# A change to a kernel

A Trainium2 kernel in Tile. Each change is traced through the code before it is run; then its result is given, and at the end why.

## The inputs

From the reference program:

~~~python
D_MODEL = 1024
BATCH = 1
SEQ = 512
DEPTH = 1
CHUNK = 64
Q_BLOCK = 128
NORM_EPS = 1e-5
POOL_WIDTH = D_MODEL // 2
POOL_WINDOWS = (2, 4, 8, 16)
POOL_GROUPS = len(POOL_WINDOWS)
POOL_GROUP_DIM = POOL_WIDTH // POOL_GROUPS
DIFF_HEADS = 4
DIFF_HEAD_DIM = 64
DIFF_V_DIM = 2 * DIFF_HEAD_DIM
DIFF_WIDTH = DIFF_HEADS * DIFF_V_DIM
QK_WIDTH = DIFF_HEADS * 2 * DIFF_HEAD_DIM
MIX_WIDTH = POOL_WIDTH + DIFF_WIDTH
IN_WIDTH = POOL_WIDTH + 2 * QK_WIDTH + DIFF_WIDTH
ROT_DIM = DIFF_HEAD_DIM // 4
ROPE_THETA = 500000.0
MEM_LEN = 256
X_HEADS = 4
X_HEAD_DIM = D_MODEL // X_HEADS
N_EXPERTS = 32
TOP_K = 4
D_EXPERT = D_MODEL
SWIGLU_ALPHA = 1.702
SWIGLU_LIMIT = 7.0
EXPERT_BLOCK = 128
HEAD_DIM = 64
RWKV_HEADS = 12
RWKV_WIDTH = RWKV_HEADS * HEAD_DIM
DECAY_LORA = 64
ICLR_LORA = 64
GATE_LORA = 128
ATTN_GROUPS = ((128, 1), (512, 4), (2048, 16))
HEADS_PER_GROUP = 4
ATTN_HEADS = HEADS_PER_GROUP * len(ATTN_GROUPS)
ATTN_WIDTH = ATTN_HEADS * HEAD_DIM
ATTN_BLOCK = 128
def setup_inputs(seed=0):
    out = dict(first_inputs(seed))
    for name, value in second_inputs(seed + 1).items():
        if name != "x":
            out[name + "_2"] = value
    return out
def setup_inputs(seed=0):
    import zlib
    import numpy as np
    out = dict(_drawn_inputs(seed))
    spreads = {}
    factors = {'lambda_k2': 5.774,
     'xattn_norm_g': 8.0,
     'mem_norm_g': 6.171,
     'b_gu': 32.221,
     'b_down': 35.615,
     'g_post_mix_2': 3.784,
     'w2_2': 8.0,
     'lnx_w_2': 4.282,
     'lnx_b_2': 8.0,
     'g_pre_ffn_2': 2.891,
     'g_post_ffn_2': 3.934,
     'ffn_norm_g': 4.378,
     'b_router': 6.622}
    for name, (base, spread) in spreads.items():
        noise = np.random.default_rng([zlib.crc32(name.encode()), seed]).standard_normal(out[name].shape)
        drawn = base * np.exp(spread * noise) if base else spread * noise
        out[name] = __import__('jax').numpy.asarray(drawn.astype(out[name].dtype))
    for name, factor in factors.items():
        out[name] = (out[name] * factor).astype(out[name].dtype)
    return out
~~~

## The kernel

This version passes the check below. Parts that the changes do not touch are left out, as marked.

~~~python
import math
from contextlib import ExitStack
import ml_dtypes
import numpy as np
import concourse.bass as bass
import concourse.tile as tile
from concourse import mybir
from concourse.masks import make_identity
F32 = mybir.dt.float32
F32R = mybir.dt.float32r
BF16 = mybir.dt.bfloat16
I32 = mybir.dt.int32
# ... lines 13 to 18 left out
S = 512
D = 1024
NT = 4
KD = 8
# ... lines 23 to 55 left out
def _consts():
# ... lines 57 to 70 left out
    ang = np.arange(S, dtype=np.float32)[:, None] * inv2[None]
# ... lines 72 to 104 left out
def pack(i):
# ... lines 106 to 149 left out
    o["w_fi"] = np.ascontiguousarray(w.transpose(3, 2, 1, 0, 4)).reshape(44, 128, 1024)
# ... lines 151 to 155 left out
class Fill:
# ... lines 157 to 160 left out
    def __call__(self, us):
        self.debt += us
        while self.debt > 0 and self.gens:
            try:
                self.debt -= next(self.gens[0])
# ... lines 166 to 169 left out
    def flush(self):
        while self.gens:
            self(1e6)
        self.debt = 0.0
def run(gen):
    for _ in gen:
        pass
class K:
    def __init__(self, tc, I, out, ctx):
        self.tc, self.nc, self.I, self.out, self.ctx = tc, tc.nc, I, out, ctx
# ... lines 180 to 189 left out
        self.active = []
# ... lines 191 to 200 left out
        return self.psp.tile([128, 512], F32, tag="ps", name="ps")
# ... lines 202 to 230 left out
    def weights(self, aps, n=None, ahead=1):
        q, i = [], 0
        for j in range(len(aps)):
            while i < len(aps) and i <= j + ahead:
# ... lines 235 to 245 left out
    def start(self, gen):
        self.active.append(gen)
        self.advance(gen)
    def advance(self, gen):
        try:
            next(gen)
        except StopIteration:
            self.active.remove(gen)
    def step(self, youngest=False):
        for gen in self.active[::-1] if youngest else list(self.active):
            self.advance(gen)
    def drain(self, youngest=False):
        while self.active:
            self.step(youngest)
# ... lines 260 to 263 left out
        nc.tensor.matmul(ps, ah, bh, start=first, stop=False)
        nc.tensor.matmul(ps, ah, bl, start=False, stop=False)
        nc.tensor.matmul(ps, al, bh, start=False, stop=last)
    def gemm_T(self, wchunks, x, kk, ntok, evac, width=128, ahead=1, lead=()):
        n, hf = kk * width, ntok // 2
        ws = self.weights(wchunks, n, ahead)
        def product(w, ps, f, ts):
            us = 6 * (ts.stop - ts.start) / 2400
            for k in range(kk):
                c = slice(k * width + f * 128, k * width + f * 128 + 128)
                self.mm3(ps[:, ts], (w[0][:, c], w[1][:, c]), (x[0](k)[:, ts], x[1](k)[:, ts]), k == 0, k == kk - 1)
                if k % 2 == 1 and k < kk - 1:
                    yield us
            return us
        first = [(w, self.bank()) for w in lead]
        for w, ps in first:
            yield (yield from product(w, ps, 0, slice(0, hf)))
        for j in range(len(lead) + len(wchunks) * width // 128):
            f, ts = j % (width // 128), slice(0, ntok)
            if first:
                (w, ps), ts = first.pop(0), slice(hf, ntok)
            else:
                w, ps = next(ws) if f == 0 else w, self.bank()
            us = yield from product(w, ps, f, ts)
            self.run_later()
            evac(j, ps[:, :ntok])
            yield us
    def gemm_N(self, wchunks, x, ntt, evac, n=512, kk=2, tail=1, ahead=1):
# ... lines 292 to 310 left out
        for tt in range(ntt):
# ... lines 312 to 314 left out
            self.step()
            evac(tt, pss[tt][:, :n])
# ... lines 317 to 393 left out
    def add_res(self, tt, ps, c0, n=512):
        x = self.xres[:, tt, c0:c0 + n]
        self.nc.vector.tensor_tensor(out=x, in0=x, in1=ps, op=ALU.add)
    def phase1(self):
        nc, tc, I = self.nc, self.tc, self.I
# ... lines 399 to 406 left out
        for tt in range(NT):
            self.start(self.norm(self.x_halves(tt), tt, 1e-5, ev))
            self.step()
        wpool = self.t("wpool")
        def pool_evac(g, ps):
            u = hp.tile([128, 16 + S], F32, tag="pu", name="pu", bufs=2)
# ... lines 413 to 415 left out
            lead = 16
            for st in range(g + 1):
                sh = 1 << st
                nx = hp.tile([128, 16 + S], F32, tag="pw", name="pw", bufs=2)
                lead = lead - sh
                nc.vector.tensor_tensor(out=nx[:, 16 - lead:], in0=cur[:, 16 - lead:],
                                        in1=cur[:, 16 - lead - sh:16 + S - sh], op=ALU.add)
# ... lines 423 to 437 left out
        g = self.gemm_T([I["w_pin"][j] for j in range(4)], h, KD, S, pool_evac)
        self.drain()
        next(g)
        nc.scalar.dma_start(out=wpool, in_=I["w_pool"])
        run(g)
# ... lines 443 to 469 left out
        def qkv(j, dst):
            run(self.gemm_N([I["w_qkv"][j, c] for c in range(4)], h, NT, lambda tt, ps: nc.scalar.copy(dst[tt], ps)))
# ... lines 472 to 505 left out
        self.drain()
        self.ckT = [self.t("ckT") for _ in range(4)]
        self.cv = [[self.t("cv") for _ in range(2)] for _ in range(2)]
        def kv():
            yield from self.gemm_T([I["w_ck"][j] for j in range(8)], m, KD, M,
# ... lines 511 to 618 left out
        lead = [self.weight(I["w_cq"][j], pool=hp) for j in range(2)]
# ... lines 620 to 623 left out
        run(self.gemm_N([I["w_out"][1, c] for c in range(4)], mix, NT, last, tail=3))
        self.drain()
        return cx, ox, c3, h, lead
# ... lines 627 to 650 left out
    def phase2(self, cx, ox, c3, h, lead):
        nc, I = self.nc, self.I
# ... lines 653 to 659 left out
        def evac(j, ps):
            qT[j] = self.t("cqT")
            nc.scalar.mul(qT[j], ps, 1.0 / 16)
        qgen = self.gemm_T([I["w_cq"][j] for j in range(2, 8)], h, KD, S, evac, lead=lead)
# ... lines 664 to 721 left out
        run(self.gemm_N([I["w_co"][1, c] for c in range(4)], o, NT, lambda tt, ps: self.start(self.route(tt, ps)), tail=3))
        self.drain(True)
        cx.close()
        self.route_end()
    def route_begin(self):
        nc, I = self.nc, self.I
# ... lines 728 to 761 left out
        self.h3d = self.dp.tile([S, D], F32, name="h3d")
# ... lines 763 to 767 left out
    def route(self, tt, ps):
# ... lines 769 to 786 left out
        for k in range(KD):
            nc.tensor.matmul(pl, xT[k // 4][:, (k % 4) * 128:(k % 4) * 128 + 128], r["wr"][:, k, :], start=k == 0, stop=k == KD - 1)
# ... lines 789 to 848 left out
    def gather(self, e):
        self.nc.gpsimd.indirect_dma_start(
            out=self.xg[e % 3], out_offset=None, in_=self.h3d[:, :],
            in_offset=bass.IndirectOffsetOnAxis(ap=self.tok_i[:, e:e + 1], axis=0),
            bounds_check=S - 1, oob_is_err=False)
# ... lines 854 to 880 left out
        nc, I = self.nc, self.I
# ... lines 882 to 885 left out
    def ada_steps(self):
        nc, I = self.nc, self.I
        p = self.mp
        c2 = p.tile([128, KD], F32, name="c2")
        nc.sync.dma_start(out=c2, in_=I["c2"])
        cs = p.tile([128, KD], F32, name="cs")
        nc.scalar.activation(out=cs, in_=c2, func=AF.Silu)
        def load(i):
            raw = p.tile([128, 1024], F32, tag="araw", name="araw", bufs=2)
            nc.sync.dma_start(out=raw, in_=I["w_ada"][i // KD, i % KD])
# ... lines 896 to 898 left out
        for cc in range(6):
            acc = p.tile([128, 1024], F32, tag="acc", name="acc", bufs=1)
            for k in range(KD):
                raw, i = nxt, cc * KD + k
                nxt = load(i + 1) if i < 6 * KD - 1 else None
# ... lines 904 to 931 left out
    def overflow(self, cnt):
        nc, tc, I = self.nc, self.tc, self.I
        xd = self.dp.tile([KD, 128, S], F32, name="ovx")
        hd = self.dp.tile([KD, 128, S], F32, name="ovh")
        with tc.If(cnt > 128), ExitStack() as c:
# ... lines 937 to 948 left out
            with tc.For_i(0, E, 1) as e:
                g = p.tile([128, NT], F32, name="ovg")
                nc.vector.tensor_copy(g.unsqueeze(2), self.gov[:, :, bass.ds(e, 1)])
                def product(src, x, bias=None):
                    pss = [[self.bank() for _ in range(2)] for _ in range(NT)]
                    for k in range(KD):
                        xk = new("ovk")
                        nc.sync.dma_start(out=xk, in_=x[k])
                        for j in range(2):
# ... lines 958 to 960 left out
                            for tt in range(NT):
                                nc.tensor.matmul(pss[tt][j], xk[:, tt * 128:(tt + 1) * 128], w, start=k == 0,
                                                 stop=bias is None and k == KD - 1)
# ... lines 964 to 992 left out
        nc, I = self.nc, self.I
# ... lines 994 to 1008 left out
    def phase4(self):
        nc, tc, I = self.nc, self.tc, self.I
# ... lines 1011 to 1021 left out
        def product(pss, weights, x, last=False):
            for c, (hi, lo) in enumerate(weights):
# ... lines 1024 to 1034 left out
                self.step()
# ... lines 1036 to 1077 left out
        def to_tokens(ps, rows, tt, g, start=True):
# ... lines 1079 to 1095 left out
        def last_rows(rows):
# ... lines 1097 to 1101 left out
            for step in range(NT + 2):
                if step < NT:
                    tt = step
# ... lines 1105 to 1110 left out
                if 0 <= step - 1 < NT:
                    tt = step - 1
                    for g in range(2):
                        self.square(fs[:, tt, 1], g, self.x_half(tt, g))
                if step >= 2:
                    tt = step - 2
# ... lines 1117 to 1130 left out
        w = again(next(w), w)
        self.route_rest()
        with tc.issue_after(self.load.ins):
            cnt = nc.values_load(self.cmax_i[0:1, 0:1], min_val=0, max_val=S)
# ... lines 1135 to 1157 left out
        w = again(next(w), w)
        g = last_rows(rows)
        next(g)
        rows.append(down(E - 1, last, w))
        self.drain()
        run(g)
# ... lines 1164 to 1168 left out
    def mod_cols(self, gname, shift, scale):
        nc = self.nc
        a = self.small("modA", [128, KD], F32, 2)
# ... lines 1172 to 1174 left out
    def combine(self, ev):
        for tt in range(NT):
            self.start(self.turn([(self.x_halves(tt), self.fdg[:, tt])], tt, ev))
            self.step()
        self.drain()
        self.nc.gpsimd.tensor_tensor(out=self.fr[:, :, 0], in0=self.fm[:, :, 0], in1=self.mhalf, op=ALU.pow)
        return self.fr
    def rwkv_prep(self, h, sp, fill, lead):
        nc, tc, I = self.nc, self.tc, self.I
# ... lines 1184 to 1220 left out
        gemm = Fill(self.gemm_T([I["w_sh"][j] for j in range(2, 20)], h, KD, S, shift_evac, lead=lead))
        def chunk():
            n = len(P) + len(used)
            while len(P) + len(used) == n:
# ... lines 1225 to 1555 left out
        ps = self.bank()
# ... lines 1557 to 1572 left out
    def attn_qk(self, h, qp, sp):
        nc, I = self.nc, self.I
# ... lines 1575 to 1578 left out
        def evac(j, ps):
# ... lines 1580 to 1592 left out
        return self.gemm_T([I["w_qk2"][j] for j in range(12)], h, KD, S, evac)
    def attn_v(self, h):
        nc, I = self.nc, self.I
        self.dVv = self.dp.tile([S, 768], F32, name="dVv")
# ... lines 1597 to 1604 left out
    def attn(self, sp, ap):
# ... lines 1606 to 1668 left out
        def step(j, b):
            if s2:
                jb, *a = s2.pop()
                pe.setdefault(jb, []).append(weigh(*a))
            if s1:
                jb, *a = s1.pop()
                s2.append((jb, *exps(*a)))
            if b < 4 and j < 4:
                s1.append((j, *scores(j, b)))
        step(0, 0)
        yield 1.6
        for j in range(4):
            for b in range(1, 4):
                step(j, b)
                yield 1.6
            step(j + 1, 0)
            yield 1.6
            step(j + 1, 4)
# ... lines 1687 to 1699 left out
    def post_norm(self, tt, y0, ps, gg, ss, out=None):
# ... lines 1701 to 1712 left out
    def stage_p(self):
        nc, tc, I = self.nc, self.tc, self.I
# ... lines 1715 to 1722 left out
        lead = [self.weight(I["w_sh"][j]) for j in range(2)]
        r = self.combine(self.evac_norm(hi, lo, a, b))
        vgen = Fill(self.attn_v(h))
        with ExitStack() as c2:
            self.rwkv_prep(h, self.pool(c2, "spA"), vgen, lead)
# ... lines 1728 to 1732 left out
        with ExitStack() as c2:
# ... lines 1734 to 1739 left out
            gates = self.gemm_T([I["w_gab"][j] for j in range(16)], h, KD, S, gevac, ahead=2)
# ... lines 1741 to 1744 left out
            while len(f.gens) > 1:
                f(1.0)
            self.run_later()
        self.c64 = self.hones
        nc.vector.scalar_tensor_tensor(out=self.c64, in0=self.hones, scalar=-1.0 / 64, in1=self.ident, op0=ALU.mult, op1=ALU.add)
        self.sel = self.small("sel", [6, 6, 64], F32, 1)
        nc.vector.tensor_copy(self.sel, self.ident[0:6, 0:6].unsqueeze(2).to_broadcast([6, 6, 64]))
        self.epsg = self.small("epsg", [128, 1], F32, 1)
        nc.vector.memset(self.epsg, 64e-5)
        self.ind = self.cst(p, "ind")
        with ExitStack() as c2:
            sp = self.pool(c2, "spC")
            cm, ca = ExitStack(), ExitStack()
            def rest():
                yield from gates
                self.run_later()
                ch.close()
                ap = self.pool(ca, "ao", side="right")
                yield from self.attn(self.pool(cm, "atP", side="right"), ap)
            f, fo = Fill(rest()), Fill()
            for step, us in self.rwkv_chain(sp):
                f(us * 4)
                fo(1.0)
                if step == 4 and us < 1:
                    fo.add(self.rwkv_out(0))
            fo.flush()
        yg, cb = {}, ExitStack()
        ao = (lambda k: self.ao[0][k], lambda k: self.ao[1][k])
        def bevac(j, ps):
            g = self.t("g")
            nc.sync.dma_start(out=g, in_=self.dGab[8 + j])
            yg[j] = self.yb.tile([128, 512], F32, name=f"yb{j}")
            nc.vector.tensor_tensor(out=yg[j], in0=g, in1=ps, op=ALU.mult)
        def attn_out():
            cm.close()
            cq.close()
            self.yb = self.pool(cb, "yb", side="right")
            yield from self.gemm_T([I["w_b"][0], I["w_b"][1]], ao, 2, S, bevac, 512)
        cy, ym, mh, ml = ExitStack(), ([], []), [], []
        def ym_split(half):
            hs = slice(half * 256, half * 256 + 256)
            for q in range(6):
                self.split(ym[0][q][:, hs], ym[1][q][:, hs], self.Y[half, q // 2][:, (q % 2) * 256:(q % 2) * 256 + 256])
        def aevac(j, ps):
            g = self.t("g")
            nc.sync.dma_start(out=g, in_=self.dGab[j])
            nc.vector.tensor_tensor(out=g, in0=g, in1=ps, op=ALU.mult)
            nc.gpsimd.tensor_tensor(out=g, in0=g, in1=yg.pop(j), op=ALU.add)
            self.split(mh[j], ml[j], g)
        def rwkv_first():
            yp = self.pool(cy, "ym", side="right")
            for part in ym:
                part.extend(yp.tile([128, 512], F32R, tag="ym", name="ym", bufs=12) for _ in range(6))
            ym_split(0)
            lead = [self.weight(I["w_a"][j], 768) for j in range(2)]
            self.ga = self.gemm_T([I["w_a"][j] for j in range(2, 8)], (lambda k: ym[0][k], lambda k: ym[1][k]), 6, S, aevac, lead=lead)
            for _ in range(6):
                yield next(self.ga)
        f.add(attn_out())
        f.add(rwkv_first())
        for us in self.rwkv_out(1):
            f(us * 2)
        f.flush()
        with ExitStack() as c2:
            sp = self.pool(c2, "spD")
            ym_split(1)
            for part, n in ((mh, "mh"), (ml, "ml")):
                part.extend(sp.tile([128, 512], F32R, name=f"{n}{j}") for j in range(8))
            run(self.ga)
            for x in (cy, cb, ca):
                x.close()
            ys, ss = {}, [self.sums() for _ in range(NT)]
            m = (lambda k: mh[k], lambda k: ml[k])
            def first(tt, ps):
                ys[tt] = self.post_first(tt, ps, self.gg[0], ss[tt])
            run(self.gemm_N([I["w_out2"][0, k] for k in range(4)], m, NT, first))
            cf = ExitStack()
            hp = self.pool(cf, "hF", side="right")
            hi, lo, h = self.halves(hp, NT)
            a, b = self.mod_cols("g_pre_ffn_2", 3, 4)
            ev = self.evac_norm(hi, lo, a, b)
            lead = [self.weight(I["w_fi"][j], pool=hp) for j in range(2)]
            def last(tt, ps):
# ... lines 1828 to 1837 stand in the diff
            ap = self.pool(c, "act")
            act = []
            def evac(j, ps):
                if j % 2 == 0:
                    t = ap.tile([128, 512], F32, name=f"act{j // 2}")
                    nc.scalar.activation(out=t, in_=ps, func=AF.Silu)
# ... lines 1844 to 1850 stand in the diff
            def part(i, k):
                if k not in parts:
                    parts.clear() if len(parts) > 3 else None
                    ah, al = self.t("ah", F32R), self.t("al", F32R)
                    self.split(ah, al, act[k])
                    parts[k] = (ah, al)
                return parts[k][i]
            x = (lambda k: part(0, k), lambda k: part(1, k))
            for j in range(2):
                parts.clear()
                def last(tt, ps, j=j):
                    if j:
                        self.start(self.post_norm(tt, ys.pop(tt), ps, self.gg[1], ss[tt], self.out))
                    else:
                        ys[tt] = self.post_first(tt, ps, self.gg[1], ss[tt])
                run(self.gemm_N([I["w_fo"][j, k] for k in range(11)], x, NT, last, tail=2 if j else 1))
            self.drain()
def emit(tc, I, out):
    with ExitStack() as ctx:
        k = K(tc, I, out, ctx)
        k.load_consts()
        k.stage_a()
        k.stage_m()
        k.stage_f(*k.stage_p())
def kernel(**inputs):
    import concourse.bacc as bacc
    from concourse.bass_utils import run_bass_kernel_spmd
    nc = bacc.Bacc("TRN2", target_bir_lowering=False, num_devices=1)
    arrays, I = {}, {}
    for name, a in pack(inputs).items():
        a = np.ascontiguousarray(a)
        arrays["in_" + name] = a
        I[name] = nc.dram_tensor("in_" + name, a.shape, mybir.dt.from_np(a.dtype), kind="ExternalInput").ap()
    out = nc.dram_tensor("out_0", (S, D), F32, kind="ExternalOutput").ap()
    with tile.TileContext(nc) as tc:
        emit(tc, I, out)
    r = run_bass_kernel_spmd(nc, [arrays], core_ids=[0])
    return r.results[0]["out_0"].reshape(1, S, D)
~~~

## The check

Each version is built for the chip and then run in the instruction-level simulator with its race detector on. The run must end, and the outputs must be finite and agree with the reference within bounds. A version can fail by a data race, a semaphore race, a deadlock, NaN or inf, wrong values, a read of memory that it has not written, or a refusal by the build. The simulator fills memory that was never written with NaN and refuses most reads of bytes that still belong to an earlier tile. Tile gives a tile its slot at its first write; tiles of one tag take their slots in the order in which the code first writes them, while other ready work may be reordered; a deadlock over slots is found when the kernel is built. The race detector takes semaphore waits and drains, with what follows from them, as order. Queue order serves between TensorE's matmuls and transposes, except in the row-tile case below; on another engine it does not order a compute instruction's write after an earlier compute instruction's read, whatever the distance. It also counts as data races, when nothing orders them, two engines on one PSUM bank and 32-partition quadrant, reads included; two matmuls from different row tiles of one tiling mode into one bank and quadrant; and two Pool instructions in which different Q7 cores both read or both write the same 16 partitions, the cores being counted from each operand's start partition. A wait on an engine's compute instruction covers its earlier compute instructions. Most reads of SBUF or PSUM bytes last written under another tensor's name are refused, padding included.

## Change 1, to the kernel above

~~~diff
--- before.py
+++ after.py
@@ -1828,10 +1828,16 @@
                 yield from self.post_norm(tt, ys.pop(tt), ps, self.gg[0], ss[tt])
                 yield from self.norm(self.x_halves(tt), tt, 1e-6, ev)
             run(self.gemm_N([I["w_out2"][1, k] for k in range(4)], m, NT, lambda tt, ps: self.start(last(tt, ps)), tail=4))
-            self.drain()
+            gf = self.gemm_T([I["w_fi"][j] for j in range(2, 44)], h, KD, S, lambda j, ps: self.ffn_evac(j, ps), lead=lead)
+            n = 8
+            while self.active or n:
+                self.step()
+                if n and len(self.active) < 3:
+                    next(gf)
+                    n -= 1
         c.close()
-        return cf, h, lead
-    def stage_f(self, cf, h, lead):
+        return cf, gf
+    def stage_f(self, cf, gf):
         nc, I = self.nc, self.I
         with ExitStack() as c:
             self.pools(c, "F", 18, 4, 4)
@@ -1844,7 +1850,8 @@
                     act.append(t)
                 else:
                     nc.vector.tensor_tensor(out=act[-1], in0=act[-1], in1=ps, op=ALU.mult)
-            run(self.gemm_T([I["w_fi"][j] for j in range(len(lead), 44)], h, KD, S, evac, lead=lead))
+            self.ffn_evac = evac
+            run(gf)
             cf.close()
             ys, ss = {}, [self.sums() for _ in range(NT)]
             parts = {}
~~~

### Trace

1. The hunks in order.
 - Hunk 1a: `self.drain()` in `stage_p` is replaced by creating `gf = self.gemm_T(...)` and by a loop that mixes `self.step()` with eight `next(gf)`. It touches tag `ps` (two lead banks), `h` (tiles of pool `hF`) and the two `lead` weights, also in `hF`.
 - Hunk 1b: the return becomes `cf, gf`, and `stage_f` takes `(self, cf, gf)`.
 - Hunk 2: `run(self.gemm_T(...))` becomes `self.ffn_evac = evac` followed by `run(gf)`.

2. Where do eight trips stop? `gemm_T` here has kk = 8, width 128, ntok 512 and hf = 256. `first` holds two (weight, bank) pairs. `product(w, ps, 0, slice(0, 256))` yields after k = 1, 3 and 5; k = 7 fails `k < kk - 1`, so it returns, and `yield (yield from ...)` gives a fourth yield. `next` 1 issues k 0-1, 2 issues k 2-3, 3 issues k 4-5, and 4 issues k 6-7. `next` 5 to 8 do the same for the second lead. The generator then rests on the yield of the second lead. `for j in range(...)` has not begun, so neither `next(ws)` nor `evac` has run.

3. Can an early product read columns of `h` that are not written yet? It reads `x[0](k)[:, 0:256]` and the `x[1]` counterpart, the tokens of tt 0 and tt 1. `run(self.gemm_N(..., tail=4))` returns after `start(last(tt, ps))` has been called for all four tt. Each evacuation is preceded by one `self.step()`, so tt 0 leads tt 1 by one step, and so on. All four generators run the same sequence, `post_norm` then `norm`. `step()` walks `list(self.active)` oldest first, and `advance` removes a generator only on `StopIteration`. So `len(self.active) < 3` means that at most tt 2 and tt 3 remain and that tt 0 and tt 1 have ended.

4. By hand from four active: the step that ends tt 0 leaves 3, and no `next` is made. The step that ends tt 1 leaves 2, and `next` 1 reads columns 0:256. The step that ends tt 2 leaves 1, then `next` 2. The step that ends tt 3 leaves 0, then `next` 3. Five more trips step an empty list and make `next` 4 to 8, after which n = 0 and the loop ends. If some generators had already ended during `gemm_N`, the threshold would be met sooner, still with tt 0 first out. The count does not admit a half-written token block.

5. Could the writes of `h` be deferred past the end of a generator, through `run_later`? Its body, and those of `norm` and `evac_norm`, are left out. In the old form `drain()` was followed directly by both lead halves of columns 0:256 and by the second half of lead 0, columns 256:512, before the first `self.run_later()`. That second half reads tt 3 with no later-call after the generators end, so tt 3's writes lie inside its generator. `last` treats tt 1 the same way. Nothing printed makes tt 0 or 1 depend on tt 2 or 3.

6. Does tt 2 or tt 3 overwrite anything that the early matmuls read? Their columns are 256:384 and 384:512, disjoint from 0:256. Where a tile is shared, Tile records the accesses and orders any overlap.

7. Who wrote the weights? `lead = [self.weight(I["w_fi"][j], pool=hp) ...]` stands before the final `gemm_N`, in the unchanged lines, so the loads are issued earlier. The pool is `hF`, opened on `cf`, which `c.close()` does not close.

8. PSUM slots. `self.bank()` is called twice at `next` 1. Lead 0's bank takes its slot at `next` 1, lead 1's at `next` 5. Both stay live until their evacuations in `stage_f`. Could this starve the transposes of tt 2 and tt 3 into a cycle? The chip has 8 banks, and `overflow` takes 4 × 2 = 8 banks of this tag at once, so the tag has eight. By `next` 1 only two tokens' norms remain, and in the trip of step 4 lead 1's bank is first written after all of them end. Their banks are freed by their own evacuations, which need nothing from `gf`. Between lead 0's first write and its evacuation, only the last advances of tt 2 and tt 3 can ask for banks. Their exact number is left out, but they are at most the tail of two norms. After that the first consumer in `stage_f` is the pair of leads itself, `first.pop(0)`, before any new `self.bank()`. No request waits on a bank that a later instruction must free.

9. Accumulation bits. The matmul with `start=True` at k = 0 of columns 256:512 clears the bits of the whole 2 KiB bank, as the Trainium skill's PSUM page says, but not the data. Columns 0:256 have had their k = 7 by then and get no further addition. Any transposes between land in other live banks. The two leads use separate banks, so neither clears the other's bits midway.

10. Bank conflict: could another engine touch a lead bank while the matmuls write it? Its only reader is `evac` after the second half, ordered by Tile's dependency on the same tile. Transpose banks belong to other tiles, and two live tiles never share a bank.

11. Crossing `c.close()`. What does the suspended generator hold? It holds `h` and `lead` in `hF`, two PSUM tiles, and `ws`. `weights` is consumed by `next(ws)` and fills its queue inside its loop, so its body starts at the first `next(ws)`, at j = 2, after `self.pools(c, "F", 18, 4, 4)`. Its tiles therefore come from the F pools. The creation of `self.psp` is left out; `bank()` draws from one attribute, and the verdict cannot rest on a guess that it is reopened per stage. That remains the residual risk.

12. Evacuation and indices. `lambda j, ps: self.ffn_evac(j, ps)` is looked up at call time, and the first call follows `self.ffn_evac = evac`. The list `range(2, 44)` has 42 chunks, and 2 + 42 = 44 evacuations, equal to the old `range(len(lead), 44)`. j = 0 makes `act0` through Silu, j = 1 multiplies into it, and j = 43 completes `act21`, so 22 tiles serve 2 × 11 chunks as before. Each `ps[:, :512]` is fully written: 0:256 in `stage_p` and 256:512 in `stage_f` for leads 0 and 1.

13. `cf.close()` still follows `run(gf)`, so the last reads of `h` precede the release. `emit` unpacks `k.stage_f(*k.stage_p())` into two arguments, matching the new signature. The name `n` feeds only the loop.

14. PE order. The first early matmuls are traced ahead of the remaining work of tt 2 and tt 3. They wait on tt 0 and tt 1 evacuations and on weight loads, all issued earlier and none needing tt 2 or tt 3. No cross-engine cycle forms. The arithmetic order inside each bank is unchanged, so the values stay the same.

15. Weighing: the riskiest new access is the read of `h[:, 0:256]` at `next` 1, closed by `len(self.active) < 3` with generators that end in order. Next is the pair of PSUM banks held across `c.close()`, supported by the lazy `ws` and by the absence of new bank requests before the leads finish. No fault follows from the printed lines; the forecast is a pass, with a small remainder for the unseen pool set-up.

Verdict before the run: it passes the check (chance of passing: 87 in 100).

### Result

The version passed the check.

## Why change 1 passed

A near version read memory that it had not written, or went out of bounds:

~~~text
RuntimeError: Attempt to read data for sbuf tensor hl_20431 (id: 3614) accessed memory that's potentially conflicting with
  - ym_19928 (line 1797, 
~~~

From that version to this one:

~~~diff
--- before.py
+++ after.py
@@ -1833,5 +1833,5 @@
             while self.active or n:
                 self.step()
-                if n:
+                if n and len(self.active) < 3:
                     next(gf)
                     n -= 1
~~~

The riskiest access is the first `next(gf)`. Its matmuls read `x[0](k)[:, ts]` and `x[1](k)[:, ts]` with `ts = slice(0, hf)`, which is columns 0:256 of `h`, tokens of tt 0 and tt 1. Those columns are written by `self.norm(self.x_halves(tt), tt, 1e-6, ev)` inside the `last` generators. A read traced ahead of its write gets no dependency on it, so the Python order of generator advances must be right. `if n and len(self.active) < 3` makes it so: `step` advances oldest first, tt 0 and tt 1 started first and run the same sequence, so two or fewer active means both have ended.

The near version had only `if n:`, so `next(gf)` ran after the first `self.step()`, with tt 1, tt 2 and tt 3 still active. Its message names a read of `hl`, the low half, over memory of `ym`. The code explains the pair: `ym` lived in a right-side pool closed by `for x in (cy, cb, ca): x.close()`, and `hF` was then opened with `side="right"`. Columns not yet written still held `ym` bytes. That such a read is refused is a rule of the stated check.

The columns of tt 2 and tt 3 are read only after the loop has emptied `self.active`.

On a chip. No chip run of this version is shown, and a pass in the simulator leaves that open.

The trace in hindsight. The forecast was right. Steps 3 and 4 decided it: fewer than three active generators means tt 0 and tt 1 have ended, and columns 0:256 need only those two. The near run confirms that this was the live risk. Recounted: 4 yields per lead half, 8 in all; 3 + 5 = 8 calls; 2 + 42 = 44 evacuations; 22 `act` tiles.

Steps 5, 8 and 11 leaned on left-out lines: the bodies of `norm` and `evac_norm`, the number of banks the last norms request, the start of `weights`, and the creation of `self.psp`. The pass settles in the build that no slot deadlock arises, and in the simulator that no write of `h` comes too late and the two lead banks survive `c.close()`.

To carry over. When a consumer generator is interleaved with producer generators, check at its first advance which columns it reads and that the gate implies every producer of those columns has already issued its writes, since a read traced earlier is not ordered after them.
